# A change to a kernel

A Trainium2 kernel in raw Bass. Each change is traced through the code before it is run; then its result is given, and at the end why.

## The inputs

From the reference program:

~~~python
D_MODEL = 1024
BATCH = 1
SEQ = 256
DEPTH = 2
N_EVEN = (DEPTH + 1) // 2
N_ODD = DEPTH // 2
D_HYENA = D_MODEL // 2
HYENA_ORDER = 2
SHORT_CONV = 3
FILTER_EMB = 33
FILTER_ORDER = 64
DECAY_FAST_PCT = 0.3
DECAY_SLOW_PCT = 1.5
DECAY_TARGET = 1e-2
HEAD_DIM = 64
N_Q_HEADS = (D_MODEL - D_HYENA) // HEAD_DIM
N_KV_HEADS = 2
WINDOW = 128
BLOCK = 128
D_IN0 = (HYENA_ORDER + 1) * D_HYENA + (N_Q_HEADS + 2 * N_KV_HEADS) * HEAD_DIM
RWKV_HEAD = 64
RWKV_HEADS = D_MODEL // RWKV_HEAD
LORA_W = 64
LORA_A = 64
LORA_G = 160
GN_EPS = 64e-5
D_FF = 2816
NORM_EPS = 1e-6
kernel_name = 'hybrid_hyena_swa_rwkv7_macaron_encoder'
~~~

The reference program's inputs, by name, type and shape:

~~~text
x: float32 [1, 256, 1024]
ffn1_norm: float32 [2, 1024]
ffn1_wg: float32 [2, 1024, 2816]
ffn1_wu: float32 [2, 1024, 2816]
ffn1_wd: float32 [2, 2816, 1024]
mix_norm: float32 [2, 1024]
ffn2_norm: float32 [2, 1024]
ffn2_wg: float32 [2, 1024, 2816]
ffn2_wu: float32 [2, 1024, 2816]
ffn2_wd: float32 [2, 2816, 1024]
ab_w_in: float32 [1, 1024, 2304]
ab_conv_w: float32 [1, 3, 1536]
ab_conv_b: float32 [1, 1536]
hy_f1_w: float32 [1, 33, 64]
hy_f1_b: float32 [1, 64]
hy_f2_w: float32 [1, 64, 64]
hy_f2_b: float32 [1, 64]
hy_f3_w: float32 [1, 64, 64]
hy_f3_b: float32 [1, 64]
hy_f4_w: float32 [1, 64, 1024]
hy_sin_freq: float32 [1, 64]
hy_bias: float32 [1, 512]
attn_q_norm: float32 [1, 64]
attn_k_norm: float32 [1, 64]
attn_sink: float32 [1, 8]
ab_w_out: float32 [1, 1024, 1024]
rw_mu: float32 [1, 6, 1024]
rw_w_r: float32 [1, 1024, 1024]
rw_w_k: float32 [1, 1024, 1024]
rw_w_v: float32 [1, 1024, 1024]
rw_w_o: float32 [1, 1024, 1024]
rw_w0: float32 [1, 2, 1024]
rw_w1: float32 [1, 2, 1024, 64]
rw_w2: float32 [1, 2, 64, 1024]
rw_a0: float32 [1, 2, 1024]
rw_a1: float32 [1, 2, 1024, 64]
rw_a2: float32 [1, 2, 64, 1024]
rw_g1: float32 [1, 1024, 160]
rw_g2: float32 [1, 160, 1024]
rw_k_k: float32 [1, 1024]
rw_k_a: float32 [1, 1024]
rw_r_k: float32 [1, 16, 64]
rw_ln_w: float32 [1, 1024]
rw_ln_b: float32 [1, 1024]
~~~

## The kernel

This version passes the check below. Parts that the changes do not touch are left out, as marked.

~~~python
import math
from contextlib import ExitStack
import numpy as np
import concourse.bass as bass
from concourse import mybir
P = 128
C = 1024
L = 256
CT = C // P
F = 2816
FT = F // P
HT = 4
NQ, NKV, HD = 8, 2, 64
LORA_G = 160
CH = 64
NCH = L // CH
NU = 2 * NCH
BLK = CT * P
# ... lines 19 to 21 left out
IN_STEPS, OUT_STEPS, RKV_STEPS, LORA_STEPS, O_STEPS = 6, 3, 8, 2, 4
# ... lines 23 to 29 left out
S_LORA = S_RKV + RKV_STEPS
S_O = S_LORA + LORA_STEPS
S_FFN[3] = S_O + O_STEPS
STEPS = S_FFN[3] + FFN_STEPS
def blocks_in(s):
# ... lines 35 to 39 left out
    return {S_OUT + 2: 2, S_O + 3: 1}.get(s, 3)
# ... lines 41 to 49 left out
LEVELS = [2, 4, 8, 16, 32]
ARENA = 18390
_cn = [("ident", P), ("istack", CH), ("blockones", P), ("ones", P), ("sel", CT * 16), ("selt", CT * P), ("perm", P),
       ("first", 2 * CH), ("first_incl", 2 * P), ("strict_incl", 2 * P), ("level", len(LEVELS) * 2 * CH), ("reset", L)]
# ... lines 54 to 68 left out
def build(nc, io):
# ... lines 70 to 76 left out
    with ctx:
        def sb(name, shape, dt=fp32):
            return ctx.enter_context(nc.sbuf_tensor(name, shape, dt))
        def sem(name):
            return ctx.enter_context(nc.semaphore(name))
        X = sb("X", [P, CT, L])
        h_offset = nc.sbuf_base
        HH = sb("HH", [P, CT, L], f32r)
        HL = sb("HL", [P, CT, L], f32r)
        XSQ = sb("XSQ", [P, CT, L])
        raw = sb("raw", [P, 2, 3 * BLK])
# ... lines 88 to 93 stand in the diff
        prod, gs, us, sg = (work[:, n, :, :] for n in range(4))
        std = sb("std", [P, L])
        rstd = sb("rstd", [P, L])
# ... lines 97 to 102 stand in the diff
        ST = bank[2]
        DN = bank[4:8]
        def pcol(name, i=0):
            return par[:, COL[name] + i:COL[name] + i + 1]
# ... lines 107 to 112 left out
        blocks_done = sem("blocks_done")
# ... lines 114 to 127 left out
        def split_hi(act, s, width=3 * BLK, slot=None, uses=None):
            slot = s % 2 if slot is None else slot
            act.wait_ge(raw_full[slot], 16 * (s // 2 + 1) if uses is None else uses)
            act.wait_ge(blocks_done, 3 * s - 3) if not (isinstance(s, int) and s < 2) else None
# ... lines 132 to 143 left out
        def three(out_ap, lo_off, slot, xh, xl, start, stop, rows=slice(0, P), m=P, **kw):
# ... lines 145 to 156 left out
        def pe_down(pe, slot, b, par_, first, last=False):
            for m in range(CT):
                dst = DN[m // 2][:, (m % 2) * L:(m % 2) * L + L]
                w = b * BLK + m * P
                a, c_ = PH[:, par_, :], PL[:, par_, :]
                ins = three(dst, w, slot, a, c_, first and m % 2 == 0, last, skip_group_check=True)
                if last and m in (3, 5):
                    ins.then_inc(blocks_done, 1)
            ins.then_inc(blocks_done, 1)
        def pe_ffn(pe, n, s0, q0):
# ... lines 167 to 171 left out
            project(GU[0][:, 0:L], p0, 0, wait=wait_h).then_inc(blocks_done, 1)
            project(GU[0][:, L:2 * L], p0, 1).then_inc(blocks_done, 1)
            pe_stats(pe, n).then_inc(blocks_done, 1)
            def step(s, f, slot, first=False):
# ... lines 176 to 179 left out
                project(g[:, 0:L], slot, 0).then_inc(blocks_done, 1)
                project(g[:, L:2 * L], slot, 1).then_inc(blocks_done, 1)
                pe.wait_ge(pl_ready, q0 + f)
                pe_down(pe, slot, 2, (slot - p0 + 1) % 2, first)
            step(s0 + 1, 1, (p0 + 1) % 2, first=True)
# ... lines 185 to 245 left out
        def dve_ffn(dve, n, s0, q0):
# ... lines 247 to 249 left out
            def glue(f, o):
                dve.wait_ge(blocks_done, 3 * s0 + 3 * f + 2)
# ... lines 252 to 269 left out
        def dve_residual(dve, s, scale):
            for part, js in enumerate(((0, 1), (2,), (3,))):
                dve.wait_ge(blocks_done, 3 * s + part + 1)
# ... lines 273 to 281 left out
        at = [0]
# ... lines 283 to 290 left out
        UQ = place(6 * L).rearrange("p (m t) -> p m t", t=L)
# ... lines 292 to 295 left out
        at[0] = NHC + NFW + 4 * 512
        YRI = place(4 * 512).rearrange("p (i k c) -> p i k c", i=2, k=2)
        at[0] = NHC + NFW + 4 * 512
# ... lines 299 to 303 left out
        at[0] = after_u
# ... lines 305 to 331 left out
        dve_own = sem("dve_own")
# ... lines 333 to 445 left out
        def pe_mix0(pe):
            s0, n = S_IN, 1
            for m in range(18):
# ... lines 449 to 454 left out
                project(UB[m % 3][:, 0:L], s % 2, b, wait=wait).then_inc(blocks_done, 1)
# ... lines 456 to 469 left out
            for j in range(5):
                dst = (bank[3], GU[1], GU[0])[j // 2][:, (j % 2) * L:(j % 2) * L + L]
# ... lines 472 to 524 left out
        def pe_out(pe, s0):
            for m in range(CT):
# ... lines 527 to 529 left out
                dst = DN[m // 2][:, (m % 2) * L:(m % 2) * L + L]
                for k in range(CT):
                    if m == 0:
                        pe.wait_ge(mix_hl, (CT if s0 == S_O else 0) + k + 1)
                    last = three(dst, b * BLK + k * P, s % 2, HH[:, k, :], HL[:, k, :], k == 0, k == CT - 1)
                    if m == CT - 1 and k == 3:
                        last.then_inc(blocks_done, 1)
                last.then_inc(blocks_done, 1)
        def dve_out(dve, s0):
            for part, (js, done) in enumerate((((0, 1), 4), ((2,), 6), ((3,), 9))):
                dve.wait_ge(blocks_done, 3 * s0 + done)
# ... lines 541 to 587 left out
        def dve_mix0(dve, own):
            tt, stt = nc.vector.tensor_tensor, nc.vector.scalar_tensor_tensor
# ... lines 590 to 600 left out
            for m in range(18):
                if m % 3 == 0:
                    next_lo(dve, S_IN + m // 3 + 1)
                dve.wait_ge(blocks_done, 3 * S_IN + m + 1)
                dst = U3[:, m, 1:L + 1] if m < 12 else UQ[:, m - 12, :]
                tt(dst, UB[m % 3][:, 0:L], rstd[:, :], ALU.mult).then_inc(u_ready, 1)
                if 1 <= m <= 12:
                    conv(m - 1)
                if m == 12:
                    own.settle()
                    tt(UC[:, 8:12, :], UC[:, 8:12, :], UC[:, 4:8, :], ALU.mult).then_inc(z_ready, 1)
# ... lines 612 to 626 left out
            for c in range(HT):
# ... lines 628 to 635 left out
                tt(y, y, UC[:, c, :], ALU.mult).then_inc(ym_ready, 1)
# ... lines 637 to 640 left out
            for j in range(5):
# ... lines 642 to 645 left out
                else:
                    own(nc.vector.tensor_scalar(UQ[:, j, :], UQ[:, j, :], pcol("k_gain"), HD ** -0.5, ALU.mult, ALU.mult))
                    own.settle()
                    tt(KN[:, 0, :], UQ[:, j, :], src, ALU.mult).then_inc(qn_ready, 1)
            for h in range(NQ):
# ... lines 651 to 654 left out
                own(stt(out=SC[:, o, :, :], in0=dist[:, :, :], scalar=-SLOPES[h],
                        in1=DN[o][:, :].rearrange("p (a k) -> p a k", a=2), op0=ALU.mult, op1=ALU.add))
# ... lines 657 to 663 left out
                own(tt(aden, asum, aes, ALU.add))
# ... lines 665 to 677 left out
        at[0] = 0
        R, K, V = (place(CT * L) for _ in range(3))
        LW = place(2 * CT * L)
        XI4, XI5 = (LW[:, n * CT * L:(n + 1) * CT * L].rearrange("p (k t) -> p k t", t=L) for n in range(2))
        place(-(arena_offset // 4 + at[0]) % 8)
        ag_at = at[0]
        AG = place(2 * CT * L)
        mixparts = nc.alloc_sbuf_tensor_at("mixparts", [P, 2, CT, L], f32r, offset=arena_offset + 4 * ag_at)
        PARTS = [(HH, HL), (mixparts[:, 0], mixparts[:, 1])]
        h_at = at[0]
# ... lines 688 to 692 left out
        at[0] = h_at
# ... lines 694 to 696 left out
        fixed = [[scan2, 2 * CT * L, 0], [work[:, :, :, :].rearrange("p i o t -> p (i o t)"), 8 * L, 0],
                 [XSQ[:, :, :].rearrange("p k t -> p (k t)"), CT * L, 0], [arena, ARENA, at[0]]]
        odd = [[scan[:, (2 * n + 1) * 3 * BLK:(2 * n + 2) * 3 * BLK], 3 * BLK, 0] for n in range(2)]
        odd.append([raw[:, 1, :], 3 * BLK, 0])
        def splace(n, pools=None):
            for pool in pools or odd + fixed:
                if pool[2] + n <= pool[1]:
                    pool[2] += n
                    return pool[0][:, pool[2] - n:pool[2]]
            raise ValueError((n, [p[1] - p[2] for p in odd + fixed]))
        def per_unit(n=NU, w=CH, pools=None):
            return splace(n * w, pools).rearrange("p (u s) -> p u s", s=w)
        def pair(n=NU, w=CH):
            return [per_unit(n, w), per_unit(n, w, fixed)]
        CE = splace(2 * L, fixed)
        AR = [a.rearrange("p u (i t) -> p u i t", i=2) for a in pair(NU, 2 * CH)]
        BQ = pair(NU, 2 * CH)
        AQ, KTK, BTK = pair(), pair(), pair()
        VTK = pair(NCH)
        QF = per_unit(pools=fixed)
        RCH, UCH, SCH0, SCH1 = (per_unit(2, pools=fixed) for _ in range(4))
# ... lines 718 to 725 stand in the diff
        TMPK = splace(L)
        RB = TMPK
        etot = [small[:, 40:48], small[:, 48:56]]
        omk = small[:, 24:24 + CT]
        GH, GL = sb("GH", [P, 2, L], f32r), sb("GL", [P, 2, L], f32r)
        blockones, istack = ccols("blockones", P), ccols("istack", CH)
        def mask64(name, off):
            return ccols(name, CH, off).rearrange("p (o s) -> p o s", o=1).broadcast_to([P, NCH, CH])
        def mask(name, z):
            return ccols(name, P, z * P).rearrange("p (o s) -> p o s", o=1).broadcast_to([P, NCH, P])
        def by_unit(a):
            return a.rearrange("p (u t) -> p u t", t=CH)
# ... lines 738 to 748 left out
        ka_ready, c_ready, e_ready = sem("ka_ready"), sem("c_ready"), sem("e_ready")
        tm_ready, rb_ready, bo_done, bo_read = sem("tm_ready"), sem("rb_ready"), sem("bo_done"), sem("bo_read")
        kd_ready, al_ready, be_ready, vc_ready = sem("kd_ready"), sem("al_ready"), sem("be_ready"), sem("vc_ready")
# ... lines 752 to 757 stand in the diff
        gn_mean, gn_sq, gn_ss, gn_root, gn_rec, gn_bc, gn_af, gn_c = (sem(f"gn_{n}") for n in
                                                                      "mean sq ss root rec bc af c".split())
        g_done, gn_n = sem("g_done"), sem("gn_n")
# ... lines 761 to 763 left out
        def pe_mix1(pe):
# ... lines 765 to 767 left out
            for i in range(6):
                for m in range(OUTS[i]):
# ... lines 770 to 776 left out
                    project(UB[g % 3][:, 0:L], s % 2, b, inp=PARTS[i % 2], wait=wait).then_inc(blocks_done, 1)
# ... lines 778 to 782 left out
            for i in range(2):
                pe.wait_ge(lr_lo, i + 1)
                s, b = S_LORA + 1, 1 + i
                for m in range(CT):
                    for z in range(2):
# ... lines 788 to 791 left out
                        r = slice(64 * z, 64 * z + 64)
                        ins = three(UB[q % 3][:, 0:L], b * BLK + m * P, s % 2, PH[r, i, :], PL[r, i, :], True, True,
                                    rows=r)
                        if m == CT - 1 and z == 1:
                            ins.then_inc(blocks_done, 1)
# ... lines 797 to 822 left out
        def heads(dst, cols, w, x, start=True, stop=True):
            for h in range(2):
                r = slice(HD * h, HD * h + HD)
                last = nc.tensor.matmul(dst[r, cols], w[r], x[r], start=start, stop=stop)
# ... lines 827 to 832 stand in the diff
            pe.wait_ge(rb_ready, t + 1)
            nc.tensor.matmul(bank[7][:, 0:L], blockones, RB, start=True, stop=True).then_inc(bo_done, 1)
        def pe_tr(pe, t, p, n):
            if n:
# ... lines 837 to 841 left out
            for c in range(NCH if n == 0 else NU):
                last = heads(bank[7], at64(c), src[:, c], istack)
            last.then_inc(tr_done, 1)
        def pe_r(pe, t, p, i):
            for z, u in enumerate(units(i)):
                if i:
                    pe.wait_ge(s_ready, 6 * t + 2 * i)
                    pe.wait_ge(uu_ready, 4 * t + i)
                    heads(bank[4], at64(z), AR[p][:, u, 0], SCH[i % 2][:, z], stop=False)
                elif z == 0:
                    pe.wait_ge(tr_ready, 3 * t + 3)
                    pe.wait_ge(t_ready, 12 * t + 12)
                    pe.wait_ge(a_ready, 2 * t + 2)
                last = heads(bank[4], at64(z), BQ[p][:, u, 0:CH], VTK[p][:, u % NCH], start=i == 0)
# ... lines 856 to 861 stand in the diff
        def pe_s(pe, t, p, i):
            if i == NCH - 1:
                return
            pe.wait_ge(uu_ready, 4 * t + i + 1)
            for z, u in enumerate(units(i)):
                dst, cols = bank[4], at64(4 + z)
                if i:
                    heads(dst, cols, istack, SCH[i % 2][:, z], stop=False)
                heads(dst, cols, KTK[p][:, u], VTK[p][:, u % NCH], start=i == 0, stop=False)
                last = heads(dst, cols, BTK[p][:, u], UCH[:, z], start=False)
            last.then_inc(s_done, 1)
        def pe_y(pe, t, p, i):
# ... lines 874 to 876 left out
            for z, u in enumerate(units(i)):
                c = u % NCH
                heads(bank[6], at64(c), VTK[p][:, c], BQ[p][:, u, CH:P], start=i == 0 and z == 0, stop=False)
                if i:
                    heads(bank[6], at64(c), SCH[i % 2][:, z], AR[p][:, u, 1], start=False, stop=False)
                last = heads(bank[6], at64(c), UCH[:, z], AQ[p][:, u], start=False, stop=i == NCH - 1 and z == 1)
            last.then_inc(y_done, 1)
        ZBANK, DBANK, BQBANK = (bank[0], bank[3]), (bank[1], bank[2]), (bank[5], bank[7])
        def pe_tile(pe, t, p, chunks, ahead):
# ... lines 886 to 889 left out
            if not (isinstance(t, int) and t == 0):
                pe.wait_ge(t_ready, 12 * t)
            for z in range(2):
                for c in range(NCH):
                    u = z * NCH + c
                    last = heads(DBANK[z], at64(c, P), beta[:, u], both(p, u))
                last.then_inc(aq_done, 1)
            for z in range(2):
                for c in range(NCH):
                    u = z * NCH + c
                    last = heads(ZBANK[z], at64(c), AR[p][:, u, 0], beta[:, u])
# ... lines 901 to 905 left out
            for z in range(2):
                for c in range(NCH):
                    u = z * NCH + c
                    last = heads(BQBANK[z], at64(c, P), kappa[:, u], both(p, u))
                last.then_inc(bq_done, 1)
            for n in range(len(LEVELS)):
                step = chunks and n < NCH
                if step:
                    pe_r(pe, t - 1, q, n)
                for z in range(2):
# ... lines 916 to 922 stand in the diff
                if step:
                    pe_u(pe, t - 1, n)
# ... lines 925 to 934 stand in the diff
                            pe_tr(pe, t, p, 0)
                        if step:
                            pe_s(pe, t - 1, q, n)
                        if n == 3:
                            if step:
# ... lines 940 to 942 left out
                if step and n < 3:
                    pe_y(pe, t - 1, q, n)
        def tile_of(a, j, z=0, n=1):
            return a[:, bass.ds(z * CT * L + j * L, L)]
        def act_operands(act, t, part):
            A, cp = nc.scalar.activation, ACT.Copy
            if part == 0:
                if not (isinstance(t, int) and t == 0):
                    act.wait_ge(al_ready, 2 * t)
                for z in range(2):
                    last = A(KAT[:, z * L:(z + 1) * L], tile_of(AG, t, z), ACT.Identity,
                             bias=small[:, bass.ds(24 + t, 1)], scale=par[:, bass.ds(COL["k_a"] + t, 1)])
                last.then_inc(ka_ready, 1)
            elif part == 1:
                if not (isinstance(t, int) and t == 0):
                    act.wait_ge(tr_done, 3 * t - 2)
                A(VC[:, :, :], tile_of(V, t).rearrange("p (c s) -> p c s", c=NCH), cp).then_inc(vc_ready, 1)
# ... lines 960 to 962 left out
                A(E1[:, :], CE[:, :], ACT.Exp, scale=-DECAY).then_inc(e_ready, 1)
                A(E3[:, :], CI[:, :], ACT.Exp, scale=DECAY).then_inc(e_ready, 1)
            elif part == 2:
                act.wait_ge(kd_ready, t + 1)
                A(E2[:, :], CI[:, :], ACT.Exp, scale=-DECAY).then_inc(e_ready, 1)
        def act_etot(act, t, p):
            A = nc.scalar.activation
            ci = CI[:, :].rearrange("p (z c t) -> p z c t", z=2, c=NCH)
            for z in range(2):
                last = A(etot[p][:, z * NCH:(z + 1) * NCH], ci[:, z, :, (CH - 1) if z == 0 else 0], ACT.Exp, scale=-DECAY)
            last.then_inc(e_ready, 1)
        def act_tr(act, t, p, n):
            act.wait_ge(tr_done, 3 * t + n + 1)
            dst = (VTK, KTK, BTK)[n][p]
            src = bank[7][:, 0:(NCH if n == 0 else NU) * CH].rearrange("p (c s) -> p c s", s=CH)
            nc.scalar.activation(dst[:, :, :], src, ACT.Copy).then_inc(tr_ready, 1)
        def act_s(act, t, p, i):
# ... lines 980 to 982 left out
            for z, u in enumerate(units(i)):
                nc.scalar.activation(SCH[(i + 1) % 2][:, z, :], bank[4][:, at64(4 + z)], ACT.Copy, scale=etot[p][:, u:u + 1])\
                    .then_inc(s_ready, 1)
        def act_tile(act, t, p, chunks, ahead):
            A, cp, q = nc.scalar.activation, ACT.Copy, 1 - p
            for z in range(2):
                act.wait_ge(a_done, 2 * t + z + 1)
                A(ABD[:, z], z_bank(z), cp).then_inc(abd_ready, 1)
            if ahead:
                act_operands(act, t + 1, 0)
            if chunks:
                act.wait_ge(e_ready, 4 * t)
            for n in range(len(LEVELS)):
# ... lines 996 to 1002 stand in the diff
                    act_s(act, t - 1, q, n)
                if ahead and n in (1, 2):
# ... lines 1005 to 1010 stand in the diff
            tt, z2 = nc.vector.tensor_tensor, slice(L, 2 * L)
            if not (isinstance(t, int) and t == 0):
                dve.wait_ge(e_ready, 4 * t)
                dve.wait_ge(al_ready, 2 * t)
            for z in range(2):
                own(nc.vector.tensor_tensor_scan(out=(CI if z == 0 else CE)[:, z * L:(z + 1) * L], data0=ccols("reset", L),
                                                 data1=tile_of(LW, t, z), initial=0.0, op0=ALU.mult, op1=ALU.add))
            own.settle()
            own(tt(CE[:, 0:L], CI[:, 0:L], tile_of(LW, t, 0), ALU.subtract))
            p1 = CE[:, z2].rearrange("p (c t) -> p c t", c=NCH)
            own(nc.vector.tensor_copy(small[:, 32:36], p1[:, :, CH - 1]))
            own.settle()
            own(tt(p1, small[:, 32:36].rearrange("p (c o) -> p c o", o=1).broadcast_to([P, NCH, CH]), p1, ALU.subtract))
            own.settle()
            tt(CI[:, z2], CE[:, z2], tile_of(LW, t, 1), ALU.add).then_inc(c_ready, 1)
        def dve_kb(dve, own, t, p):
            tt = nc.vector.tensor_tensor
# ... lines 1028 to 1030 left out
            for z in range(2):
                own(tt(BB[p][:, z * L:(z + 1) * L], tile_of(AG, t, z), tile_of(KK, t), ALU.mult))
                ins = tt(KD[p][:, z * L:(z + 1) * L], KAT[:, z * L:(z + 1) * L], tile_of(K, t), ALU.mult)
# ... lines 1034 to 1036 left out
        def dve_rb(dve, t):
            dve.wait_ge(tm_ready, t + 1)
            nc.vector.scalar_tensor_tensor(out=RB, in0=tile_of(R, t), scalar=par[:, bass.ds(COL["r_k"] + t, 1)], in1=TMPK,
# ... lines 1040 to 1060 left out
        def dve_uc(dve, t, i):
            dve.wait_ge(uu_done, 4 * t + i + 1)
            nc.vector.tensor_copy(UCH[:, :, :], bank[4][:, P:2 * P].rearrange("p (z v) -> p z v", z=2)).then_inc(uu_ready, 1)
        def dve_yt(dve, t):
# ... lines 1065 to 1070 stand in the diff
            def units_of(b):
                return b[:, :].rearrange("p (c s) -> p c s", c=NCH)
            for z in range(2):
                dve.wait_ge(aq_done, 2 * t + z + 1)
                aq = units_of(DBANK[z])
                own(tt(TQ[:, z, 1], aq[:, :, 0:CH], mask64("first_incl", z * P), ALU.mult))
                own(tt(AQ[p][:, z * NCH:(z + 1) * NCH, :], aq[:, :, CH:P], mask64("first_incl", z * P + CH), ALU.mult))
                dve.wait_ge(abd_ready, 2 * t + z + 1)
                own(tt(TQ[:, z, 0], ABD[:, z], mask64("first", z * CH), ALU.mult))
                own.settle()
                tq = TQ[:, z].rearrange("p i c s -> p (i c) s")
                tt(tq, tq, eye, ALU.add).then_inc(t_ready, 1)
            if chunks:
                dve_rc(dve, t - 1, 0)
            for z in range(2):
                dve.wait_ge(bq_done, 2 * t + z + 1)
                tt(BQ[p][:, z * NCH:(z + 1) * NCH, :], units_of(BQBANK[z]), mask("strict_incl", z), ALU.mult).then_inc(a_ready, 1)
            for n in range(len(LEVELS)):
                step = chunks and n < NCH
                if step and n:
                    dve_rc(dve, t - 1, n)
                for z in range(2):
                    if z == 0 and step:
# ... lines 1094 to 1105 stand in the diff
                    dve_kb(dve, own, t + 1, q)
                if n == 3:
                    if chunks:
                        dve_yt(dve, t - 1)
                    if ahead:
                        dve_alpha(dve, t + 1, q)
                    dve_bonus(dve, t)
                if ahead and n == 4:
                    dve_rb(dve, t + 1)
        def pool_mixes(pool):
            pool.wait_ge(hx_ready, 1)
            for n in range(2):
# ... lines 1118 to 1120 left out
                for k in range(CT):
                    pool.wait_ge(pool_own, n * CT + k + 1)
                    nc.gpsimd.tensor_tensor(XI[4 + n][:, k, :], XI[4 + n][:, k, :], H[:, k, 1:L + 1], ALU.add)\
                        .then_inc(xp_ready, 1)
        def pool_last(pool):
            pool.wait_ge(hi_ready, S_O + 2)
            pool.wait_ge(lo_ready, S_O + 1)
            slot = (S_O + 1) % 2
            nc.gpsimd.tensor_tensor(WL[:, slot, :], raw[:, slot, :], WH[:, slot, :].bitcast(fp32), ALU.subtract)\
                .then_inc(lo_ready, 1)
        def pool_operands(pool, t, p, part):
            g = nc.gpsimd.tensor_tensor
            if part == 0:
                pool.wait_ge(kd_ready, t + 1)
                pool.wait_ge(e_ready, 4 * t + 2)
                g(BB[p], BB[p], E3, ALU.mult).then_inc(be_ready, 1)
            else:
                if not (isinstance(t, int) and t == 0):
                    pool.wait_ge(bo_done, t)
                g(TMPK, KD[p][:, 0:L], KD[p][:, L:2 * L], ALU.add).then_inc(tm_ready, 1)
                pool.wait_ge(tm_ready, t + 1)
                g(KD[p], KD[p], E3, ALU.mult).then_inc(be_ready, 1)
        def pool_tile(pool, t, p, ahead):
            for n in range(len(LEVELS)):
                for z in range(2):
                    if n == 0:
# ... lines 1147 to 1156 stand in the diff
            act_root(act, 4, (st_ready, 2))
            def hi(i, k):
                if i < 4:
                    act.wait_ge(xi_ready, CT * i + k + 1)
                else:
                    act.wait_ge(xp_ready, CT * (i - 4) + k + 1)
                if i >= 2 and k == 0:
                    act.wait_ge(blocks_done, 3 * s0 + FIRST[i - 2] + OUTS[i - 2])
                A(PARTS[i % 2][0][:, k, :], XI[i][:, k, :], ACT.Copy).then_inc(mx_hh, 1)
            for k in range(CT):
                hi(0, k)
            for i in range(6):
                for m in range(OUTS[i]):
                    g = FIRST[i] + m
                    if g % 3 == 0 and s0 + g // 3 + 1 < S_O:
                        next_hi(act, s0 + g // 3 + 1)
                    act.wait_ge(blocks_done, 3 * s0 + g + 1)
                    src = UB[g % 3][:, 0:L]
                    if i < 3:
                        A((R, K, V)[i][:, m * L:(m + 1) * L], src, ACT.Copy).then_inc(rkv_ready, 1)
                        hi(i + 1, m)
                    elif i == 3:
                        A(HID[:, 0, :], src, ACT.Tanh).then_inc(rkv_ready, 1)
                        act.wait_ge(rkv_ready, g + 1)
                        A(PH[:, 0, :], HID[:, 0, :], ACT.Copy).then_inc(lr_hi, 1)
                    elif i == 4:
                        A(HID[:, 1, :], src, ACT.Copy).then_inc(rkv_ready, 1)
                        act.wait_ge(rkv_ready, g + 1)
                        A(PH[:, 1, :], HID[:, 1, :], ACT.Copy).then_inc(lr_hi, 1)
                    else:
                        act.wait_ge(lr_lo, m + 1)
                        A(HID[:, m, :], src, ACT.Sigmoid).then_inc(rkv_ready, 1)
                        act.wait_ge(rkv_ready, g + 1)
                        A(GH[:, m, :], HID[:, m, :], ACT.Copy).then_inc(lr_hi, 1)
# ... lines 1191 to 1193 left out
                if i == 3:
                    act.wait_ge(mx_hl, 4 * CT)
                    for j in range(CT):
                        A(KSQ[:, j, :], K[:, j * L:(j + 1) * L], ACT.Square, scale=pcol("k_k", j)).then_inc(kk_sq, 1)
                if i == 4:
                    act.wait_ge(kk_max, 1)
                    A(RN[:, 0, :], KSQ[0:16, 0, :], ACT.Sqrt).then_inc(kk_root, 1)
            act.wait_ge(mx_hl, 6 * CT)
            q = 0
            for i, dst in enumerate((LW, AG)):
                for m in range(CT):
                    for z in range(2):
                        if m == CT - 1 and z == 1:
                            act.wait_ge(blocks_done, 3 * (S_LORA + 1) + 2 + i)
                        else:
                            act.wait_ge(lr_done, q + 1 - i)
                        A(dst[:, (z * CT + m) * L:(z * CT + m + 1) * L], UB[q % 3][:, 0:L], ACT.Sigmoid,
# ... lines 1211 to 1213 left out
            for part in range(3):
                act_operands(act, 0, part)
            act_etot(act, 0, 0)
            def act_step(t, p, c, a):
                act_tile(act, t, p, c, a)
                if not c:
                    next_hi(act, S_O)
# ... lines 1221 to 1226 left out
            next_hi(act, S_O + 1)
            act_groupnorm(act)
        def dve_mix1(dve, own):
            V_ = nc.vector
            tt, ts, stt = V_.tensor_tensor, V_.tensor_scalar, V_.scalar_tensor_tensor
# ... lines 1232 to 1244 left out
            def mix(i):
                if i:
                    dve.wait_ge(mx_hl, CT * i)
                for k in range(CT):
                    stt(out=XI[i][:, k, :], in0=XX[:, k, :], scalar=pcol("mu", MIXES[i] * CT + k), in1=H[:, k, 1:L + 1],
                        op0=ALU.mult, op1=ALU.add).then_inc(xi_ready, 1)
# ... lines 1251 to 1258 left out
            for i in range(6):
                for m in range(OUTS[i]):
# ... lines 1261 to 1263 left out
                    if i >= 3:
                        dve.wait_ge(lr_hi, g - 23)
                        hi, lo_, o = (PH, PL, i - 3) if i < 5 else (GH, GL, m)
                        tt(lo_[:, o, :], HID[:, o, :], hi[:, o, :].bitcast(fp32), ALU.subtract).then_inc(lr_lo, 1)
# ... lines 1268 to 1289 left out
            dve.wait_ge(blocks_done, 3 * S_O)
# ... lines 1291 to 1330 left out
        def dve_center(dve, js):
            for j in js:
                dve.wait_ge(gn_mean, min(2 * (j // 2) + 2, CT - 1) if j < CT - 1 else CT)
                nc.vector.scalar_tensor_tensor(out=ytile(j), in0=mean_bank(j), scalar=-1.0 / HD, in1=ytile(j),
                                               op0=ALU.mult, op1=ALU.add).then_inc(gn_c, 1)
        def pe_gate(pe, js):
            for j in js:
                pe.wait_ge(gn_c, min(2 * (j // 2) + 2, CT - 1))
                for i in range(2):
                    last = three(half_bank(MB, j), i * BLK + j * P, S_O % 2, GH[:, i, :], GL[:, i, :], i == 0, i == 1)
                    if j == CT - 1:
                        last.then_inc(blocks_done, 1)
                if j < CT - 1:
                    last.then_inc(g_done, 1)
        def pe_groupnorm(pe):
            pe.wait_ge(lo_ready, S_O + 1)
# ... lines 1347 to 1358 left out
            pe.wait_ge(lo_ready, S_O + 2)
            pe.wait_ge(gn_root, 1)
            for k in range(CT):
# ... lines 1362 to 1364 left out
                for m in range(2):
                    g = m + 2
                    last = three(half_bank(OB, m), g % 3 * BLK + k * P, (S_O + g // 3) % 2, HH[:, k, :], HL[:, k, :],
                                 k == 0 and m == 0, k == CT - 1, skip_group_check=True)
                    if k == CT - 1:
                        last.then_inc(blocks_done, 1)
            for m in range(2, CT):
                g = m + 2
                s, b = S_O + g // 3, g % 3
# ... lines 1374 to 1377 left out
                for k in range(CT):
                    last = three(half_bank(OB, m), b * BLK + k * P, s % 2, HH[:, k, :], HL[:, k, :], k == 0, k == CT - 1)
                    if m == CT - 1 and k in (2, 5):
                        last.then_inc(blocks_done, 1)
                last.then_inc(blocks_done, 1)
        def act_groupnorm(act):
            A = nc.scalar.activation
            act.wait_ge(bo_read, CT)
            for j in range(CT):
                A(K[:, j * L:(j + 1) * L], K[:, j * L:(j + 1) * L], ACT.Identity, bias=pcol("ln_b", j)).then_inc(gn_af, 1)
            act_squares_y(act, (CT - 1,))
            act.wait_ge(gn_ss, 1)
            A(RN[:, 0, :], bank[7][0:16, 0:L], ACT.Sqrt, bias=eps6[0:16, 1:2], scale=1.0 / HD).then_inc(gn_root, 1)
            for j in range(CT):
                act_mixed(act, j, CT)
            for s in (2, 3, 4):
                next_hi(act, S_O + s)
        def dve_groupnorm(dve, own):
            tt, stt = nc.vector.tensor_tensor, nc.vector.scalar_tensor_tensor
            def gated(js):
                for j in js:
                    if j < CT - 2:
                        dve.wait_ge(g_done, 2 * (j // 2) + 2)
                    else:
                        dve.wait_ge(blocks_done, 3 * S_O + 2)
# ... lines 1403 to 1405 left out
                    own(tt(k, k, half_bank(MB, j), ALU.mult))
# ... lines 1407 to 1413 left out
            for j in range(CT + 1):
                if j in (1, 2, 3):
                    gated((j + 4,))
                if j < CT:
                    own.settle()
                    dve.wait_ge(gn_bc, j + 1)
                    tt(ytile(j), ytile(j), bank[4 + j % 2][:, 0:L], ALU.mult).then_inc(gn_n, 1)
# ... lines 1421 to 1423 left out
                    tt(ymix[:, j % 2, :], ytile(j), K[:, j * L:(j + 1) * L], ALU.add).then_inc(ym_ready, 1)
                if j:
                    dve_mixed(dve, j - 1, CT)
            for s in (2, 3, 4):
                next_lo(dve, S_O + s)
            for part, (js, done) in enumerate((((0, 1), 6), ((2,), 8), ((3,), 12))):
                dve.wait_ge(blocks_done, 3 * S_O + done)
                for j in js:
                    last = tt(X[:, 2 * j:2 * j + 2, :], OB[j][:, :].rearrange("p (a n) -> p a n", a=2),
                              X[:, 2 * j:2 * j + 2, :], ALU.add)
                last.then_inc(x_ready, 1)
        @block.sync
        def _(sp):
            for dst, src in ((hcst, hconst_d), (fw, fw_d), (par[:, :], par_d), (cst[:, :], const_d), (X[:, :, :], xT)):
                sp.dma_start(dst, src).then_inc(loaded, 16)
            for s in range(2):
                sp.dma_start(raw[:, s, :], stream[s]).then_inc(raw_full[s], 16)
            def load(s, u):
                sp.dma_start(raw[:, u, :], stream[s]).then_inc(raw_full[u], 16)
            for first, end in ((2, S_O + 1), (S_O + 1, STEPS)):
                if first == S_O + 1:
                    sp.wait_ge(t_ready, 12 * CT)
                n = (end - first) // 2
                if n <= 0:
                    continue
                with sp.Fori(0, n) as i:
                    for u in range(2):
                        sp.wait_ge(lo_ready, 2 * i + (first - 1 + u))
                        load(2 * i + (first + u), (first + u) % 2)
                for s in range(first + 2 * n, end):
                    sp.wait_ge(lo_ready, s - 1)
                    load(s, s % 2)
            sp.wait_ge(x_ready, 3 * len(NORM_TILES))
            sp.dma_start(out, X[:, :, :]).then_inc(stored, 16)
            sp.wait_ge(stored, 16)
        @block.tensor
        def _(pe):
# ... lines 1461 to 1469 left out
        def _(act):
# ... lines 1471 to 1485 left out
            act_mix1(act)
            act_norm_in(act, 5, ("ffn2_norm", CT))
            act_ffn(act, 5, S_FFN[3], 3 * FT)
        @block.gpsimd
# ... lines 1490 to 1495 stand in the diff
            pool_last(pool)
        @block.vector
        def _(dve):
            own = Own(dve, dve_own)
# ... lines 1500 to 1522 left out
def _consts():
# ... lines 1524 to 1528 left out
    put("istack", np.tile(np.eye(CH), (2, 1)))
    put("blockones", (r[:, None] // HD == r[None, :] // HD) * 1.0)
    put("ones", np.ones((P, P)))
    for j in range(CT):
        put("sel", (np.arange(16)[None, :] == 2 * j + r[:, None] // HD) * 1.0, 16 * j)
        put("selt", (r[:, None] == 2 * j + r[None, :] // HD) * 1.0, P * j)
    put("perm", (r[:, None] == (r[None, :] + HD) % P) * 1.0)
    t, s = np.arange(CH)[:, None], np.arange(CH)[None, :]
    for z in range(2):
        pair = (t // 2 == s // 2) & ((t > s) if z == 0 else (t < s))
        before = (s < t) if z == 0 else (s > t)
        incl = np.tile((before | (s == t)).T * 1.0, (2, 1))
        put("first", np.tile(pair * 1.0, (2, 1)), z * CH)
        put("first_incl", np.concatenate([np.tile(pair.T * 1.0, (2, 1)), incl], 1), z * P)
        put("strict_incl", np.concatenate([np.tile(before.T * 1.0, (2, 1)), incl], 1), z * P)
        for n, b in enumerate(LEVELS):
            m = (t // (2 * b) == s // (2 * b)) & ((t // b > s // b) if z == 0 else (t // b < s // b))
            put("level", np.tile(m * 1.0, (2, 1)), (z * len(LEVELS) + n) * CH)
    put("reset", np.tile((np.arange(L) % CH != 0) * 1.0, (P, 1)))
    return c
def _hconsts():
# ... lines 1550 to 1559 left out
    tt = (t.astype(f32) / f32(L - 1)).astype(f32)
    deltas = np.abs(np.linspace(math.log(1e-2) / 1.5, math.log(1e-2) / 0.3, 512).astype(f32))
    put("window", np.exp((-tt[:, None] * deltas[None, :]).astype(np.float64)))
# ... lines 1563 to 1567 left out
    feat = np.concatenate([tt[:, None], np.cos(ang), -np.sin(ang)], axis=1)
    c[:FILTER_EMB, HC["feat"]:HC["feat"] + L] = feat.T
    return c
def _blocks(i):
# ... lines 1572 to 1576 left out
    for n, (name, layer) in enumerate((("ffn1", 0), ("ffn2", 0), ("ffn1", 1), ("ffn2", 1))):
        g, u, d = (i[f"{name}_{k}"][layer] for k in ("wg", "wu", "wd"))
# ... lines 1579 to 1628 left out
def kernel(**inputs):
# ... lines 1630 to 1633 left out
    io = [nc.dram_tensor(n, a.shape, mybir.dt.float32, kind="ExternalInput").ap() for n, a in arrays.items()]
    io.append(nc.dram_tensor("out", (P, CT, L), mybir.dt.float32, kind="ExternalOutput").ap())
# ... lines 1636 to 1639 left out
~~~

## The check

Each version is built for the chip and then run in the instruction-level simulator with its race detector on. The run must end, and the outputs must be finite and agree with the reference within bounds. A version can fail by a data race, a semaphore race, a deadlock, NaN or inf, wrong values, a read of memory that it has not written, or a refusal by the build. The simulator fills memory that was never written with NaN and refuses most reads of bytes that still belong to an earlier tile. The race detector takes semaphore waits and drains, with what follows from them, as order. Queue order serves between TensorE's matmuls and transposes, except in the row-tile case below; on another engine it does not order a compute instruction's write after an earlier compute instruction's read, whatever the distance. It also counts as data races, when nothing orders them, two engines on one PSUM bank and 32-partition quadrant, reads included; two matmuls from different row tiles of one tiling mode into one bank and quadrant; and two Pool instructions in which different Q7 cores both read or both write the same 16 partitions, the cores being counted from each operand's start partition. A wait on an engine's compute instruction covers its earlier compute instructions. Most reads of SBUF or PSUM bytes last written under another tensor's name are refused, padding included.

## Change 1, to the kernel above

~~~diff
--- before.py
+++ after.py
@@ -88,6 +88,7 @@
         w_offset = nc.sbuf_base
         WH = sb("WH", [P, 2, 3 * BLK], f32r)
         WL = sb("WL", [P, 2, 3 * BLK], f32r)
+        p_offset = nc.sbuf_base
         PH = sb("PH", [P, 2, L], f32r)
         PL = sb("PL", [P, 2, L], f32r)
         work = sb("work", [P, 4, 2, L])
@@ -97,6 +98,7 @@
         par = sb("par", [P, NPAR])
         cst = sb("cst", [P, NCONST])
         scan = nc.alloc_sbuf_tensor_at("scan", [P, 4 * 3 * BLK], fp32, offset=w_offset)
+        scan3 = nc.alloc_sbuf_tensor_at("scan3", [P, 4 * L], fp32, offset=p_offset)
         scan2 = nc.alloc_sbuf_tensor_at("scan2", [P, 2 * CT * L], fp32, offset=h_offset)
         bank = [ctx.enter_context(nc.psum_tensor(f"bank{i}", [P, 512], fp32)) for i in range(8)]
         GU = bank[0:2]
@@ -718,8 +720,11 @@
         SCH = (SCH0, SCH1)
         BB, KD = ([splace(2 * L), splace(2 * L)] for _ in range(2))
         TQ = splace(2 * NU * CH).rearrange("p (z i c s) -> p z i c s", z=2, i=2, c=NCH)
-        ABD, ZB = (splace(NU * CH).rearrange("p (z c s) -> p z c s", z=2, c=NCH) for _ in range(2))
+        ABD = splace(NU * CH).rearrange("p (z c s) -> p z c s", z=2, c=NCH)
+        zpools = [[scan3, 4 * L, 0]] + odd + fixed
         XL = [splace(NU * CH).rearrange("p (z c s) -> p z c s", z=2, c=NCH) for _ in LEVELS]
+        ZB = [splace(NU * CH, zpools).rearrange("p (z c s) -> p z c s", z=2, c=NCH) for _ in LEVELS[:-1]]
+        ZB.append(splace(NU * CH // 2, zpools).rearrange("p (z c s) -> p z c s", z=2, c=NCH))
         VC = per_unit(NCH)
         E2, E3 = (splace(2 * L) for _ in range(2))
         E1, KAT = CE, E2
@@ -752,6 +757,7 @@
         tr_done, tr_ready, a_done, a_ready = sem("tr_done"), sem("tr_ready"), sem("a_done"), sem("a_ready")
         aq_done, bq_done, abd_ready = sem("aq_done"), sem("bq_done"), sem("abd_ready")
         xl_ready, z_done, zb_ready, d_done, t_ready = (sem(n) for n in "xl_ready z_done zb_ready d_done t_ready".split())
+        zb_clear, qf_ready = sem("zb_clear"), sem("qf_ready")
         r_done, r_ready, uu_done, uu_ready, y_done, s_done, s_ready = (
             sem(n) for n in "r_done r_ready uu_done uu_ready y_done s_done s_ready".split())
         yt_ready = sem("yt_ready")
@@ -827,6 +833,17 @@
             return last
         def both(p, u):
             return AR[p][:, u].rearrange("p i t -> p (i t)")
+        def side(a, n, h):
+            b = LEVELS[n]
+            return a.rearrange("p (k h b) -> p k h b", h=2, b=b)[:, :, h, :]
+        def late(z):
+            return 1 - z
+        def side_heads(dst, at, n, w, x):
+            for h in range(2):
+                r = slice(HD * h, HD * h + HD)
+                out_ = dst[r, at:at + CH // 2].rearrange("p (k b) -> p k b", b=LEVELS[n])
+                last = nc.tensor.matmul(out_, w[r], x[r], start=True, stop=True)
+            return last
         def at64(n, w=CH):
             return slice(n * w, (n + 1) * w)
         def pe_bonus(pe, t):
@@ -856,6 +873,8 @@
             last.then_inc(r_done, 1)
         def pe_u(pe, t, i):
             pe.wait_ge(r_ready, 4 * t + i + 1)
+            if i == 0:
+                pe.wait_ge(qf_ready, 2 * t + 2)
             for z, u in enumerate(units(i)):
                 last = heads(bank[4], at64(2 + z), QF[:, u], RCH[:, z])
             last.then_inc(uu_done, 1)
@@ -916,7 +935,7 @@
                     pe.wait_ge(xl_ready, 10 * t + 2 * n + z + 1)
                     pe.wait_ge(t_ready, 12 * t + 2 * n + z + 1)
                     for c in range(NCH):
-                        last = heads(ZBANK[z], at64(c), XL[n][:, z, c], TQ[:, z, 1, c])
+                        last = side_heads(ZBANK[z], c * CH // 2, n, XL[n][:, z, c], side(TQ[:, z, 1, c], n, late(z)))
                     last.then_inc(z_done, 1)
                 if n in (1, 2):
                     pe_tr(pe, t, p, n)
@@ -925,10 +944,13 @@
                 for z in range(2):
                     pe.wait_ge(zb_ready, 10 * t + 2 * n + z + 1)
                     for c in range(NCH):
-                        last = heads(DBANK[z], at64(NCH + c), TQ[:, z, 0, c], ZB[:, z, c])
+                        zb = ZB[n][:, z, c]
+                        zb = side(zb, n, late(z)) if n < len(LEVELS) - 1 else zb.rearrange("p (k b) -> p k b", k=1)
+                        last = side_heads(DBANK[z], P + c * CH // 2, n, TQ[:, z, 0, c], zb)
                     if n < len(LEVELS) - 1:
                         for c in range(NCH):
-                            last = heads(DBANK[z], at64(c), ZB[:, z, c], TQ[:, z, 0, c])
+                            last = side_heads(DBANK[z], c * CH // 2, n, ZB[n][:, z, c],
+                                              side(TQ[:, z, 0, c], n, 1 - late(z)))
                     last.then_inc(d_done, 1)
                     if z == 0:
                         if n == 0:
@@ -996,7 +1018,14 @@
                 step = chunks and n < NCH
                 for z in range(2):
                     act.wait_ge(z_done, 10 * t + 2 * n + z + 1)
-                    A(ZB[:, z], z_bank(z), cp).then_inc(zb_ready, 1)
+                    if n == 0 and t == 0 and z == 0:
+                        act.wait_ge(zb_clear, 1)
+                    zb = ZB[n][:, z].rearrange("p c s -> p (c s)")
+                    if n < len(LEVELS) - 1:
+                        zb = side(zb, n, late(z))
+                    else:
+                        zb = zb.rearrange("p (k b) -> p k b", b=LEVELS[n])
+                    A(zb, ZBANK[z][:, 0:P].rearrange("p (k b) -> p k b", b=LEVELS[n]), cp).then_inc(zb_ready, 1)
                 if n < 3:
                     act_tr(act, t, p, n)
                 if step:
@@ -1005,6 +1034,11 @@
                     act_operands(act, t + 1, n)
                 if ahead and n == 3:
                     act_etot(act, t + 1, q)
+            for z in range(2):
+                act.wait_ge(t_ready, 12 * t + 10 + z - 1)
+                keep = side(TQ[:, z, 1].rearrange("p c s -> p (c s)"), len(LEVELS) - 1, 1 - late(z))
+                A(side(QF[:, z * NCH:(z + 1) * NCH, :].rearrange("p c s -> p (c s)"), len(LEVELS) - 1, 1 - late(z)), keep, cp)\
+                    .then_inc(qf_ready, 1)
         def z_bank(z):
             return ZBANK[z][:, 0:NCH * CH].rearrange("p (c s) -> p c s", s=CH)
         def dve_prefix(dve, own, t):
@@ -1065,6 +1099,10 @@
             dve.wait_ge(y_done, 4 * t + 4)
             dve.wait_ge(rb_ready, t + 1)
             nc.vector.tensor_scalar(tile_of(R, t), bank[6][:, 0:L], 1.0, None, ALU.mult).then_inc(yt_ready, 1)
+        def both_sides(a, b, h):
+            w = NCH * CH
+            first, step = (0, w + b) if h else (b, w - b)
+            return bass.AP(a.tensor, a.offset + first, [[a.ap[0][0], P], [step, 2], [2 * b, w // (2 * b)], [1, b]])
         def dve_tile(dve, t, p, chunks, ahead, own):
             tt, q = nc.vector.tensor_tensor, 1 - p
             eye = istack.rearrange("p (o s) -> p o s", o=1).broadcast_to([P, 2 * NCH, CH])
@@ -1094,12 +1132,14 @@
                         dve_uc(dve, t - 1, n)
                     dve.wait_ge(d_done, 10 * t + 2 * n + z + 1)
                     dve.wait_ge(t_ready, 12 * t + 2 * n + z + 1)
+                    b = LEVELS[n]
                     if n < len(LEVELS) - 1:
-                        tq = TQ[:, z].rearrange("p i c s -> p (i c s)")
-                        tt(tq, tq, DBANK[z][:, :], ALU.add).then_inc(t_ready, 1)
+                        tq = both_sides(TQ[:, z], b, late(z))
+                        tt(tq, tq, DBANK[z][:, 0:L].rearrange("p (i k b) -> p i k b", i=2, b=b), ALU.add).then_inc(t_ready, 1)
                     else:
-                        tt(QF[:, z * NCH:(z + 1) * NCH, :], TQ[:, z, 1],
-                           DBANK[z][:, L:2 * L].rearrange("p (c s) -> p c s", s=CH), ALU.add).then_inc(t_ready, 1)
+                        tt(side(QF[:, z * NCH:(z + 1) * NCH, :].rearrange("p u s -> p (u s)"), n, late(z)),
+                           side(TQ[:, z, 1].rearrange("p c s -> p (c s)"), n, late(z)),
+                           DBANK[z][:, P:L].rearrange("p (k b) -> p k b", b=b), ALU.add).then_inc(t_ready, 1)
                 if ahead and n == 0:
                     dve_prefix(dve, own, t + 1)
                 if ahead and n == 1:
@@ -1147,10 +1187,9 @@
                         pool.wait_ge(abd_ready, 2 * t + z + 1)
                     nc.gpsimd.tensor_tensor(XL[n][:, z], ABD[:, z], mask64("level", (z * len(LEVELS) + n) * CH), ALU.mult)\
                         .then_inc(xl_ready, 1)
-                if ahead and n == 2:
-                    pool_operands(pool, t + 1, 1 - p, 0)
-                if ahead and n == 3:
-                    pool_operands(pool, t + 1, 1 - p, 1)
+            if ahead:
+                for part in range(2):
+                    pool_operands(pool, t + 1, 1 - p, part)
         def act_mix1(act):
             s0 = S_RKV
             A = nc.scalar.activation
@@ -1490,6 +1529,10 @@
         def _(pool):
             pool_mixes(pool)
             pool.wait_ge(kk_ready, 1)
+            pool.wait_ge(blocks_done, 3 * S_O)
+            for zb in ZB[:-1]:
+                last = nc.gpsimd.memset(zb, 0.0)
+            last.then_inc(zb_clear, 1)
             for part in range(2):
                 pool_operands(pool, 0, 0, part)
             tiles(lambda t, p, c, a: pool_tile(pool, t, p, a))
~~~

### Trace

**Step 1, the hunks.**
- `scan3`, 4·L floats, is laid over `PH` and `PL`.
- `ZB` becomes five buffers, one per level (the last of half size). They draw on `scan3`, then `odd` and `fixed`; `XL` is placed before them.
- New semaphores: `zb_clear`, `qf_ready`.
- New helpers: `side`, `late`, `side_heads`.
- `pe_u` gains a wait on `qf_ready` at i == 0.
- PE's Z and D matmuls now compute half the columns: ZBANK columns 0:128, DBANK columns 0:128 and 128:256.
- ACT copies Z into one side of `ZB[n]`, and after the level loop copies half of `TQ[:, z, 1]` into `QF`.
- DVE adds through `both_sides`; the last level writes half of `QF`.
- Pool's operand work moves after the level loop, and Pool zeroes `ZB[:-1]` first.

**Step 2, space and shapes of ZB.** Does each view fit? NU·CH = 8·64 = 512 floats, so `scan3` with 1024 floats holds `ZB[0]` and `ZB[1]`. `PH` and `PL` are 512 floats each, so the alias covers exactly both. `ZB[4]` has 256 floats, z=2, c=4, s=32, and `zb.rearrange("p (k b) -> p k b", k=1)` gives b=32 = LEVELS[4]. The other ZBs fall in the `odd` and `fixed` pools, whose cursors are not counted through here. `splace` raises if nothing fits; the total is not formed here.

**Step 3, zeroing.** At levels 0 to 3 only the `late(z)` side is written by ACT, yet PE uses the full 64-column `ZB[n][:, z, c]` as stationary operand. Who writes the other side? `nc.gpsimd.memset(zb, 0.0)` does, after `blocks_done` reaches 3·S_O. That count covers the LoRA matmuls reading `PH` and `PL`. ACT waits `zb_clear` 1 at t = 0, z = 0, before its first write to ZB, and PE follows through `zb_ready`. The zero side is never rewritten while tiles run. Whether other last readers of bytes under `ZB[2]` and `ZB[3]` are done depends on left-out lines.

**Step 4, columns.** For z=0, late = 1. DBANK 0:128 receives `side(TQ[:, z, 0, c], n, 0)`, and 128:256 receives the late side for i=1. `both_sides(…, h=1)` starts at 0 with step w+b: i=0 at side 0, i=1 at w+b, which is side 1. For z=1, h=0: start b, step w−b, so i=0 at side 1 and i=1 at w, side 0. Both match PE's placement. For b=2, w=256: 64 groups of 2, step 4, giving 128 columns per i. The operands are legal: one PSUM input, and partitions from dim 0.

**Step 5, t_ready counts.** Per tile: two increments at the eye addition, then two per level, 12 in all. After level 3, z=0 stands at 12t+9 and z=1 at 12t+10. ACT's `t_ready, 12 * t + 10 + z - 1` waits exactly 12t+9 and 12t+10, when `TQ[:, z, 1]` is final, since level 4 writes `QF`. The read-after-write side is sound.

**Step 6, QF.** Could ACT overwrite `QF` while PE's `pe_u(t-1, 3)` reads it? ACT's level-4 copy waits `z_done` of level 4, issued by PE after `pe_u` at n = 3. A wait on a PE matmul covers the earlier ones, so that write is ordered. DVE and ACT write disjoint halves. PE's next reader waits `qf_ready` 2t+2 for tile t, reached after both copies, and its DVE half through `t_ready`, 12(t+1), at the head of the next `pe_tile`.

**Step 7, Pool order.** With operands moved last, does a cycle arise? DVE's `dve_rb(dve, t + 1)` at n = 4 needs `tm_ready` from part 1. Pool's five `XL` levels wait only for `abd_ready` of this tile. Part 1 waits `bo_done` t+1 for tile t+1, from the previous bonus. No loop shows.

**Step 8, TQ after the new read.** ACT now reads `TQ[:, z, 1]` at the very end of tile t. Who next writes those bytes? DVE in tile t+1: `own(tt(TQ[:, z, 1], aq[:, :, 0:CH], …))`. Its wait is `dve.wait_ge(aq_done, 2 * t + z + 1)`. Take t=0 and t=1.
- ACT's last signal before the copies is the level-4, z=1 `zb_ready`, value 10. PE consumes it and raises `d_done` 10.
- DVE adds into `QF` and `t_ready` reaches 12.
- PE enters tile 1, passes `pe.wait_ge(t_ready, 12 * t)` = 12, issues the AQ matmuls, and `aq_done` reaches 3.
- DVE passes `aq_done` 3 and writes `TQ[:, 0, 1]`.

None of these links passes through ACT's `QF` copies. They only need `t_ready` 9 and 10 and run on ACT after that last `zb_ready`.

**Step 9, does another signal close it?** `qf_ready` is waited on only in `pe_u`, which comes in tile 1 after the level-0 Z matmuls, later than AQ and not on DVE. The next ACT increment in `act_tile` is `abd_ready` 3, but DVE waits it only after writing `TQ[:, 0, 1]`: `dve.wait_ge(abd_ready, …)` stands two lines below. For z=1 that z=0 wait does come first, and it covers ACT's earlier copies; so z=1 closes. For z=0 it does not.

`e_ready` from `act_etot` is raised at n=3, before the copies. `ka_ready`, `vc_ready` and the E1, E3, E2 operands for tile 1 come no later than n=2. Pool's `be_ready` and `tm_ready` rest on those. The left-out lines at the head of `pe_tile` are unchanged, so they cannot name `qf_ready`, and no older ACT increment follows the copies before `abd_ready`, save an unseen `next_hi` after the first tile. Later tile changes have not even that.

The Trainium skill's overview says engines run in parallel and synchronize only through semaphores, so unsynchronized access to the same memory is a real hazard. ACT's read of `TQ[:, 0, 1]` side 0 and DVE's next write of all of it are unordered.

**Step 10, remaining places.** FFN reuse of `PH` and `PL` comes after the mixer on ACT, with PE's ZB reads behind many waits. ZBANK's next A matmuls overwrite columns after `t_ready`, itself behind ACT's Z copies through `zb_ready` and `d_done`. Those accesses are ordered.

**Step 11, forecast.** The layout, counts and zeroing hold as printed. The fault expected first is the write-after-read on `TQ[:, 0, 1]` between ACT's keep-copy at the end of one tile and DVE's mask write in the next. The missing order does not depend on timing, so a detector counting only semaphore order should report it at the first tile change, or soon after. Residual doubt lies in the left-out tile loop and ACT lines.

Verdict before the run: it fails with a data race (chance of passing: 10 in 100).

### Result

The version failed with a data race.

~~~text
RaceCondition: Single-core race (core 0)
WRITE(raw) without proper synchronization with prior op READ(raw) which is Activation instruction #522, but this WRITE is only synchronized with Activation instructions through #521.
Prior Instruction I-8402 : ACT Activation wait:S[t_ready]>=21 out=[dt.float32@work_set+256:[[2048, 128], [64, 4], [1, 32]]] in=[dt.float32@raw_set+3328:[[6144, 128], [64, 4], [1, 32]], 0, 1, 0] func=ActivationFunctionType.Copy  update:S[qf_ready]++1
Current Instruction I-10184 : DVE TensorTensor wait:S[aq_done]>=5 out=[dt.float32@raw_set+3328:[[6144, 128], [1, 256]]] in=[dt.float32@bank1_set:[[512, 128], [128, 4], [1, 64]], dt.float32@cst_set+1856:[[3264, 128], [0, 4], [1, 64]]] op=AluOpType.mult  update:S[dve_own]++1
~~~

## Trying a fix

Steps 8 and 9 found it: I-8402 (t_ready 21) is tile 1's z = 0 keep-copy, I-10184 (aq_done 5) tile 2's mask write. DVE needs a `qf_ready` wait. Same slip: SP reloads `raw[:, 1, :]`, where raw_set+3328 puts `TQ`, on `t_ready` 96 alone.

~~~diff
--- before.py
+++ after.py
@@ -1111,4 +1111,6 @@
             for z in range(2):
                 dve.wait_ge(aq_done, 2 * t + z + 1)
+                if not (isinstance(t, int) and t == 0):
+                    dve.wait_ge(qf_ready, 2 * t + z - 1)
                 aq = units_of(DBANK[z])
                 own(tt(TQ[:, z, 1], aq[:, :, 0:CH], mask64("first_incl", z * P), ALU.mult))
@@ -1483,4 +1485,5 @@
                 if first == S_O + 1:
                     sp.wait_ge(t_ready, 12 * CT)
+                    sp.wait_ge(qf_ready, 2 * CT)
                 n = (end - first) // 2
                 if n <= 0:
~~~

Each tile raises `qf_ready` twice, so tile t waits 2t-1 and 2t before overwriting the two `TQ[:, z, 1]`, and SP waits 16 before the load. The copies need only earlier DVE signals, so the waits should close no cycle. The remaining risk is a later hidden race where the new `ZB` buffers share bytes with tensors used after the mixer, which rests partly on left-out lines. A pass is likelier than not. Chance of passing: 80 in 100.

The patched version passed the check.

The patched version passes, so the reported race is gone; it was not run on a chip. It cures the fault and keeps the change. DVE's z = 0 mask write and SP's load now wait for ACT's copies. The z = 1 wait adds no order, since `abd_ready` covers it. SP's line was not tested alone. "on `t_ready` 96 alone" is false: `lo_ready` is waited too, and whether that wait covers the copies rests on left-out lines, so no run shows that SP's line is needed. "only earlier DVE signals" omits the `z_done` waits ahead of the copies on ACT.

## Why change 1 failed

The rule that decides is the check's: only semaphore waits and drains, with what follows from them, order two engines. The overview page agrees. Before the change DVE itself wrote all of `QF` from `TQ[:, z, 1]`, and its next mask write came behind its own `t_ready` through PE's AQ matmuls; ACT had no such read.

The same rule bears on SP's load into `raw` after the last tile, but no run reported that pair. A chip could read overwritten `TQ`; how often is not run.

The trace in hindsight. Steps 8 and 9 decided it and hold for the reported pair. The result settles step 11's hedge: the report came at the change from tile 1 to tile 2, not from tile 0 to 1. Step 9's "unseen `next_hi` after the first tile" likely explains that, but its body is left out. Step 8 asked who next writes the bytes and named DVE only; after the last tile it is SP's load into `raw`, which the patched version also guards. Steps 2 and 3 left the places of `ZB[2]` and `ZB[3]` open; the patched version's pass raises no objection in the simulator.

To carry over. When a change gives another engine a late read of a scratch buffer, find every next writer of those bytes, in the next loop trip and after the last one, including a DMA refilling aliased memory, and check that semaphore waits or drains, with what follows from them, order it after that read.
